# A change to a kernel

A Trainium2 kernel in raw Bass. Each change is traced through the code before it is run; then its result is given, and at the end why.

## The inputs

From the reference program:

~~~python
D_MODEL = 1024
BATCH = 1
SEQ = 256
DEPTH = 2
EPS = 1e-6
HG_HEADS = 4
HG_HEAD_DIM = 128
HG_DIM = HG_HEADS * HG_HEAD_DIM
GLA_HEADS = 4
GLA_DK = 64
GLA_DV = 128
GLA_KDIM = GLA_HEADS * GLA_DK
GLA_VDIM = GLA_HEADS * GLA_DV
GLA_RANK = 16
GLA_TAU = 16.0
LA_CHUNK = 64
NSA_HEADS = 8
NSA_KV_GROUPS = 2
NSA_REP = NSA_HEADS // NSA_KV_GROUPS
NSA_DH = 64
NSA_DIM = NSA_HEADS * NSA_DH
NSA_KV_DIM = NSA_KV_GROUPS * NSA_DH
CMP_STRIDE = 16
CMP_BLK = 2 * CMP_STRIDE
CMP_HID = 128
SLC_BLK = 64
N_SEL = 16
WIN = 512
Q_BLOCK = 128
ROPE_THETA = 500000.0
ROT_DIM = NSA_DH // 4
N_BRANCH = 3
FF_DIM = ((8 * D_MODEL // 3 + 255) // 256) * 256
IN_SPLITS = (HG_DIM, HG_DIM, HG_DIM, HG_DIM,
             GLA_KDIM, GLA_KDIM, GLA_VDIM, GLA_RANK, GLA_VDIM,
             NSA_DIM, NSA_KV_DIM, NSA_KV_DIM, NSA_KV_DIM, NSA_KV_DIM, NSA_KV_DIM, NSA_KV_DIM,
             3 * NSA_HEADS,
             N_BRANCH * D_MODEL)
IN_COLS = sum(IN_SPLITS)
CHUNK = 64
N_ODD = DEPTH // 2
def setup_inputs(seed=0):
    out = dict(first_inputs(seed))
    for name, value in second_inputs(seed + 1).items():
        if name != "x":
            out[name + "_2"] = value
    return out
def setup_inputs(seed=0):
    import zlib
    import numpy as np
    out = dict(_drawn_inputs(seed))
    spreads = {}
    factors = {'hg_lb': 2.908,
     'hg_norm_g': 4.204,
     'gla_norm_g': 3.474,
     'cmp_pos_k': 22.271,
     'pool_scale_2': 3.583,
     'rel_bias_2': 4.864,
     'ssm_conv_b_2': 5.849,
     'ssm_D_2': 3.702,
     'ssm_norm_w_2': 3.419,
     'moe_b_group_2': 17.644,
     'moe_b_expert_2': 22.626,
     'cmp_pos_v': 2.886,
     'norm2_g': 3.132}
    for name, (base, spread) in spreads.items():
        noise = np.random.default_rng([zlib.crc32(name.encode()), seed]).standard_normal(out[name].shape)
        drawn = base * np.exp(spread * noise) if base else spread * noise
        out[name] = __import__('jax').numpy.asarray(drawn.astype(out[name].dtype))
    for name, factor in factors.items():
        out[name] = (out[name] * factor).astype(out[name].dtype)
    return out
~~~

## The kernel

This version passes the check below. Parts that the changes do not touch are left out, as marked.

~~~python
from contextlib import ExitStack
import numpy as np
import concourse.bass as bass
from concourse import mybir
ALU = mybir.AluOpType
ACT = mybir.ActivationFunctionType
F32 = mybir.dt.float32
U32 = mybir.dt.uint32
AX_X = mybir.AxisListType.X
P = 128
T = 256
TT = T // P
D = 1024
KD = D // P
DEPTH = 2
EPS = 1e-6
NEG = -1e30
F32R = mybir.dt.float32r
BLOCKS = 8
UNIT = BLOCKS * P
RING = 4
BANK = 512
# ... lines 23 to 27 left out
NCMP = T // CMP_STRIDE - 1
ROT = NSA_DH // 4
# ... lines 30 to 39 left out
KS = SSM_IN // P
SSM_H, SSM_P, SSM_G, SSM_N, SSM_CONV = 32, 64, 8, 128, 4
KX = (SSM_IN + 2 * SSM_G * SSM_N) // P
E_G, E_PER = 4, 8
E_N = E_G * E_PER
# ... lines 45 to 108 left out
def stream_hybrid(w_in, w1k, w1v, br_hg, br_gla, br_nsa, w_out, wg, wu, wd):
    def cols(name):
# ... lines 111 to 121 left out
    for b, w in enumerate((br_hg, br_gla, br_nsa)):
        branch = feature(w)
# ... lines 124 to 144 left out
def constants():
# ... lines 146 to 148 left out
    upper = (s_ <= t_).astype(np.float32)
    ones = np.ones((P, P), np.float32)
    zeros = np.zeros((P, P), np.float32)
    rot = np.zeros((P, P), np.float32)
    half = ROT // 2
    for base in (0, NSA_DH):
# ... lines 155 to 162 left out
    for base in (0, NSA_DH):
# ... lines 164 to 192 left out
class Count:
    def __init__(self, sem):
        self.sem, self.n, self.base = sem, 0, 0
    def one(self):
# ... lines 197 to 206 left out
        self.dram, self.raw, self.high, self.low, self.raw_full = dram, raw, high, low, raw_full
# ... lines 208 to 218 left out
class Units:
# ... lines 220 to 233 left out
    def done(self, i):
        return self.ring.unit_done.sem, self.done0 + i + 1
# ... lines 236 to 238 left out
    def halves(self, i):
        s = (self.first + i) % RING
        return self.ring.high[:, s, :], self.ring.low[:, s, :]
    def scalar(self, act, i):
        if self.more[i]:
            s = (self.first + i) % RING
            act.wait_ge(*self.done(i))
            act.wait_ge(self.ring.raw_full[s], 16 * self.turn[i])
            self.ring.round_high(act, s).then_inc(self.ring.high_done.sem, 1)
    def vector(self, dve, i):
        if self.more[i]:
            dve.wait_ge(self.ring.high_done.sem, self.high0 + i + 1)
            self.ring.take_low(dve, (self.first + i) % RING).then_inc(self.ring.split.sem, 1)
# ... lines 252 to 261 left out
class Product:
# ... lines 263 to 287 left out
    def tensor(self, pe, x, j, only=None):
        b, before, done, tiles = self.pairs[j]
# ... lines 290 to 293 left out
        for m in range(tiles):
# ... lines 295 to 309 left out
            for k in range(self.kt):
                if blk % BLOCKS == 0 or (m == 0 and k == 0):
                    high, low = self.units.arrived(pe, blk // BLOCKS)
# ... lines 313 to 322 left out
        self.ps, self.read, self.done, self.first, self.n = ps, read, done, first, n
# ... lines 324 to 329 left out
def hybrid_and_moe(nc, stream, const_in, par1_in, lb_in, par2_in, ada_in, c_in, bias_in, tables_in, x_in, out):
    with ExitStack() as everywhere:
        def sem(name):
            return everywhere.enter_context(nc.semaphore(name))
        counts = []
        def signal(name):
            counts.append(Count(sem(name)))
            return counts[-1]
        def sb(name, shape, scope=everywhere, dt=F32):
            return scope.enter_context(nc.sbuf_tensor(name, shape, dt))
        ps = everywhere.enter_context(nc.psum_tensor("ps", [P, 8, BANK], F32))
        raw = sb("raw", [P, RING, UNIT])
        high = sb("high", [P, RING, UNIT], dt=F32R)
        low = sb("low", [P, RING, UNIT], dt=F32R)
# ... lines 344 to 350 left out
        sq = sb("sq", [P, KD, T])
# ... lines 352 to 358 left out
        def C(name, lo=0, n=None):
            at, w = CONST[name]
            tile, at = (const, at) if at < N_KEPT else (const1, at - N_KEPT)
            return tile[:, at + lo:at + lo + (w - lo if n is None else n)]
# ... lines 363 to 368 left out
        ident, ones = C("ident"), C("ones")
# ... lines 370 to 377 left out
        squares, summed, variance, deviation = (signal(n) for n in ("squares", "summed", "variance", "deviation"))
        to_pe, to_pe2, to_act, to_act2, to_dve, to_dve2, c_ready = (
            signal(n) for n in ("for_tensor", "for_tensor2", "for_scalar", "for_scalar2", "for_vector",
                                "for_vector2", "silu_of_c_ready"))
        pv_done, pt_ready, pt_done, score_done, prob_ready = (
            signal(n) for n in ("values_weighted", "transposed_ready", "transposed", "scores_done", "probs_ready"))
        def flat(a):
            return a.rearrange("p a b -> p (a b)")
# ... lines 386 to 389 left out
        def tell(ins, count):
            return ins.then_inc(count.sem, count.one())
# ... lines 392 to 436 left out
        def rms_norm(gain, shift=None, out=None, width=D):
            out, halves = (sq if out is None else out), out is not xT
            with new_block() as block:
                @block.scalar
                def _(act):
                    done = InOrder(act, act_step)
                    act.wait_ge(variance.sem, variance.base + 1)
                    tell(act.activation(stat[:, 1, :], stat[:, 0, :], ACT.Sqrt), deviation)
                    for k in range(0, KD if halves else 0, 2):
                        act.wait_ge(to_act.sem, to_act.base + k // 2 + 1)
# ... lines 447 to 452 left out
                def _(dve):
                    done = InOrder(dve, dve_step)
                    tell(dve.tensor_scalar(stat[:, 0, :], ps[:, 4, 0:T], 1.0 / width, EPS, ALU.mult, ALU.add), variance)
                    dve.wait_ge(deviation.sem, deviation.base + 1)
# ... lines 457 to 466 left out
        def low_half(dve, c, x):
            dve.wait_ge(to_dve.sem, to_dve.base + c + 1)
            dve.tensor_tensor(hl[:, 2 * c:2 * c + 2, :], x[:, 2 * c:2 * c + 2, :], hh[:, 2 * c:2 * c + 2, :].bitcast(F32),
                              ALU.subtract)
        def residual_product(n_units, kt, x, gate=None, mods=None):
# ... lines 472 to 521 left out
        with new_block() as block:
            @block.vector
            def _(dve):
# ... lines 525 to 529 left out
                dve.wait_ge(to_dve.sem, to_dve.base + 1)
# ... lines 531 to 533 left out
                dve.wait_ge(to_dve.sem, to_dve.base + 2)
# ... lines 535 to 541 left out
            def _(act):
                for c in range(KD // 2):
                    square_tiles(act, c)
                act.wait_ge(to_act.sem, to_act.base + 1)
                act.activation(lbw[:, 3, :], lbw[:, 1, :], ACT.Exp)
                tell(act.activation(lbw[:, 4, :], lbw[:, 2, :], ACT.Exp), to_dve)
                act.wait_ge(to_act.sem, to_act.base + 2)
# ... lines 549 to 567 left out
            def tensor(self, pe, p):
                _, prod, j = self.pairs[p]
                prod.tensor(pe, h, j)
            def scalar(self, act, p):
                name, prod, j = self.pairs[p]
                units = self.units(p)
                for i in units[:-1]:
                    self.w.scalar(act, i)
                if name in ("hq", "hog", "gog"):
                    dst = {"hq": hq, "hog": hog, "gog": gog}[name]
                    acc = prod.wait(act, j)
                    act.activation(dst[:, 2 * j:2 * j + 2, :], acc.rearrange("p (m t) -> p m t", m=2), ACT.Silu) \
                        .then_inc(prod.read(j), 1)
                self.w.scalar(act, units[-1])
            def vector(self, dve, p):
                name, prod, j = self.pairs[p]
                units = self.units(p)
                for i in units[:-1]:
                    self.w.vector(dve, i)
                if name not in ("hq", "hog", "gog"):
                    acc = prod.wait(dve, j)
                    acc3 = acc.rearrange("p (m t) -> p m t", m=2)
                    if name == "misc":
                        dve.tensor_copy(glr[0:GLA_RANK, :], acc[0:GLA_RANK, 0:T])
                        ins = dve.tensor_copy(glr[32:32 + 24, :], acc[32:32 + 24, 0:T])
                    elif name == "gq":
                        ins = dve.tensor_scalar(gq[:, :, :], acc3, GLA_DK ** -0.5, None, ALU.mult)
                    elif name in ("hi", "gv", "nvsw"):
                        dst = {"hi": hv, "gv": gv, "nvsw": vsw}[name]
                        ins = dve.tensor_copy(dst[:, :, j * 2 * P:(j + 1) * 2 * P], acc3)
                    else:
                        dst = {"hf": hf, "gk": gk, "nkc": qk[:, 4:6, :], "nks": qk[:, 6:8, :], "nkw": qk[:, 8:10, :],
                               "nq": qk[:, 0:4, :], "nvc": vc}[name]
                        ins = dve.tensor_copy(dst[:, 2 * j:2 * j + 2, :], acc3)
                    ins.then_inc(prod.read(j), 1)
                self.w.vector(dve, units[-1])
# ... lines 604 to 628 left out
        def prepare_hgrn(layer, proj, n):
# ... lines 630 to 632 left out
            with new_block() as block:
# ... lines 634 to 641 left out
                def _(dve):
# ... lines 643 to 646 left out
                    dve.wait_ge(to_dve.sem, to_dve.base + 1)
# ... lines 648 to 656 left out
                    dve.wait_ge(to_dve.sem, to_dve.base + 2)
# ... lines 658 to 663 left out
                def _(act):
                    log_sigmoid_tail(act, dist, (to_act.sem, to_act.base + 1), to_dve)
                    proj.scalar(act, mine[0])
                    act.wait_ge(to_act.sem, to_act.base + 2)
                    act.activation(flat(hk[:, :, :]), flat(hk[:, :, :]), ACT.Exp)
                    log_sigmoid_tail(act, dist, (to_act.sem, to_act.base + 3), to_dve)
                    for p in mine[1:]:
                        proj.scalar(act, p)
        def prepare_gla(proj, n):
            mine = proj.take(n)
            with new_block() as block:
# ... lines 675 to 690 left out
                def _(dve):
                    done = InOrder(dve, dve_step)
                    dve.wait_ge(to_dve.sem, to_dve.base + 1)
# ... lines 694 to 696 left out
                    dve.wait_ge(to_dve.sem, to_dve.base + 2)
# ... lines 698 to 707 left out
                def _(act):
                    for p in mine:
                        proj.scalar(act, p)
                    log_sigmoid_tail(act, W[:, 2, 0:2 * T], (to_act.sem, to_act.base + 1), to_dve2)
# ... lines 712 to 717 stand in the diff
            n = tiles * T
            fold = [W[:, 1, 0:n], W[:, 2, 0:n]]
            gh, gl = (rounded[:, i * 2 * BANK:(i + 1) * 2 * BANK].rearrange("p (t n) -> p t n", t=TT) for i in range(2))
            qf, kf = flat(q[:, :, :]), flat(k[:, :, :])
# ... lines 722 to 741 left out
            with new_block() as block:
# ... lines 743 to 746 left out
                def _(dve):
# ... lines 748 to 754 left out
                    def halves(a, lv):
# ... lines 756 to 782 left out
                    for step in range(LAST + 1):
# ... lines 784 to 786 left out
                            pick(step)
                        if step:
                            for p in mine[step - 1:step]:
# ... lines 790 to 813 stand in the diff
                def _(act):
                    act.wait_ge(g_turned.sem, g_turned.base + 1)
                    for t in range(TT):
                        ins = act.copy(gh[:, t, 0:wide], ps[:, t, 0:wide])
# ... lines 818 to 846 left out
                    act.wait_ge(pv_done.sem, pv_done.base + 1)
                    act.wait_ge(to_pe.sem, to_pe.base + LAST)
                    for i in range(2):
# ... lines 850 to 860 stand in the diff
                def _(pe):
                    for t in range(TT):
                        for f in range(tiles):
                            ins = pe.transpose(ps[:, t, f * P:(f + 1) * P], g[:, f, t * P:(t + 1) * P], ident)
# ... lines 865 to 911 left out
                    for h in range(4):
                        cols = slice(h * P, (h + 1) * P)
                        for t in range(TT):
# ... lines 915 to 920 left out
                            pe.matmul(o[:, 0:CHUNK], v[0:CHUNK, t, cols], first[0:CHUNK, i, :], start=(t == 0),
                                      stop=True, skip_group_check=True)
                            ins = pe.matmul(o[:, CHUNK:P], v[:, t, cols], scores[:, i, :], start=(t == 0), stop=True,
# ... lines 924 to 933 stand in the diff
            parts = ((0, P), (P, 3 * P))
            @block.tensor
            def _(pe):
# ... lines 937 to 959 left out
            def _(dve):
# ... lines 961 to 973 left out
                def normalise(i):
                    s = small[:, i % 2, :]
                    dve.wait_ge(to_dve.sem, to_dve.base + i + 1)
                    done(dve.reciprocal(s[:, 6:8], s[:, 4:6]))
                    if weight_of(i) is not None:
                        done(dve.tensor_tensor(s[:, 6:8], s[:, 6:8], weight_of(i), ALU.mult))
                    for t, (lo, hi) in enumerate(parts):
                        ins = dve.tensor_scalar(prob[i % 2][:, lo:hi], prob[i % 2][:, lo:hi], s[:, 6 + t:7 + t], None,
                                                ALU.mult)
                    tell(ins, prob_ready)
# ... lines 984 to 992 left out
            def _(act):
                def exponentials(i):
                    s = small[:, i % 2, :]
                    act.wait_ge(to_act.sem, to_act.base + i + 1)
# ... lines 997 to 1010 left out
        class Mix:
# ... lines 1012 to 1030 left out
            def tensor(self, pe, p):
                n, c = divmod(p, 3)
                if c < 2:
                    self.gate[n].tensor(pe, h, 0, only=c)
                else:
                    b = n // (KD // 2)
                    self.branch[n].tensor(pe, (yh[:, b, :, :], yl[:, b, :, :]), 0)
            def scalar(self, act, p):
                n, c = divmod(p, 3)
                w, i = self.units[p]
                if c == 1:
                    acc = self.gate[n].wait(act, 0)
                    if n >= 2:
                        self.branch[n - 2].after_read(act, 0)
                    act.activation(self.sig(n), acc, ACT.Tanh, scale=0.5).then_inc(self.gate[n].read(0), 1)
                w.scalar(act, i)
            def vector(self, dve, p):
                n, c = divmod(p, 3)
                w, i = self.units[p]
                if c == 2:
                    b, j = n // (KD // 2), n % (KD // 2)
                    acc = self.branch[n].wait(dve, 0)
                    self.gate[n].after_read(dve, 0)
                    m = flat((hk, hog)[j // 2][:, j % 2 * 2:j % 2 * 2 + 2, :])
                    if b == 0:
                        dve.scalar_tensor_tensor(m, self.sig(n), 1.0, acc, ALU.add, ALU.mult).then_inc(self.branch[n].read(0), 1)
                    else:
                        part = flat(hq[:, j % 2 * 2:j % 2 * 2 + 2, :])
                        dve.scalar_tensor_tensor(part, self.sig(n), 1.0, acc, ALU.add, ALU.mult).then_inc(self.branch[n].read(0), 1)
                        self.branch[n].after_read(dve, 0)
                        tell(dve.tensor_tensor(m, m, part, ALU.add), mixed)
                w.vector(dve, i)
# ... lines 1063 to 1071 left out
        def mix_rest(mix, turns):
# ... lines 1073 to 1089 left out
            with new_block() as block:
# ... lines 1091 to 1096 left out
                def _(dve):
                    for c in range(KD // 2):
                        dve.wait_ge(to_dve.sem, to_dve.base + c + 1)
# ... lines 1100 to 1103 left out
        def rope(mix, turns):
            mine = mix.take(turns)
            with new_block() as block:
# ... lines 1107 to 1123 left out
                def _(dve):
                    done = InOrder(dve, dve_step)
                    cos, sin = (C(n).unsqueeze(1).broadcast_to([P, 2, T]) for n in ("cos", "sin"))
                    for j in range(5):
                        x = qk[:, 2 * j:2 * j + 2, :]
                        turned = W[:, j % 2, 0:BANK].rearrange("p (m t) -> p m t", m=2)
                        dve.wait_ge(to_dve.sem, to_dve.base + j + 1)
# ... lines 1131 to 1138 left out
        def compress(w, mix, turns):
            cols = 2 * NCMP + 2
# ... lines 1141 to 1143 left out
            with new_block() as block:
# ... lines 1145 to 1149 left out
                def _(dve):
# ... lines 1151 to 1163 left out
                    for i in range(2):
                        dve.wait_ge(to_dve.sem, to_dve.base + i + 1)
# ... lines 1166 to 1178 left out
                    dve.wait_ge(to_dve.sem, to_dve.base + 3)
# ... lines 1180 to 1183 left out
                def _(pe):
                    for p in mine:
                        mix.tensor(pe, p)
                    for i in range(2):
                        pe.wait_ge(to_pe.sem, to_pe.base + i + 1)
                        halves = [w.arrived(pe, 2 * i + u) for u in range(2)]
# ... lines 1190 to 1207 left out
                def _(act):
                    for p in mine[:2]:
                        mix.scalar(act, p)
                    for i in range(2):
                        act.wait_ge(to_act.sem, to_act.base + i + 1)
# ... lines 1213 to 1215 left out
                    for i in range(2):
                        w.scalar(act, 2 * i)
                        act.wait_ge(to_act.sem, to_act.base + i + 3)
# ... lines 1219 to 1225 left out
        def compressed_probabilities(mix, turns):
# ... lines 1227 to 1232 left out
            with new_block() as block:
# ... lines 1234 to 1252 left out
                def _(dve):
# ... lines 1254 to 1270 left out
                    gate = gates[:, :, :].rearrange("p t (h k) -> p t h k", k=3)[:, :, :, 0]
# ... lines 1272 to 1348 left out
            def scalar(self, act):
                act.wait_ge(c_loaded, 16 * (self.layer + 1))
                tell(act.activation(self.c[:, :], self.c[:, :], ACT.Silu), c_ready)
            def vector(self, dve, upto):
                for i in range(self.dealt, min(upto, ADA)):
                    if i == 0:
                        dve.wait_ge(c_ready.sem, c_ready.base + 1)
                    dve.wait_ge(ada_full[i % 2], self.full0 + 16 * (i // 2 + 1))
                    r = self.rows[:, i % 2, :]
                    dve.scalar_tensor_tensor(r, r, 1.0, self.c[:, :], ALU.mult, ALU.mult,
                                             accum_out=self.now[:, i:i + 1]).then_inc(ada_used.sem, ada_used.one())
                    self.dealt = i + 1
# ... lines 1361 to 1408 left out
        for layer in range(DEPTH):
# ... lines 1410 to 1425 left out
            yh = sb(f"yh_{layer}", [P, 3, 4, T], branches, F32R)
            yl = sb(f"yl_{layer}", [P, 3, 4, T], branches, F32R)
            W = sb(f"W_{layer}", [P, 3, 4 * T], branches)
            scores = sb(f"scores_{layer}", [P, 8, CHUNK], branches)
            rounded = sb(f"rounded_{layer}", [P, 4 * BANK], branches, F32R)
            cstat = sb(f"cstat_{layer}", [P, 4, 16], branches)
# ... lines 1432 to 1443 left out
            proj = Projections()
# ... lines 1445 to 1491 left out
        def gate(l, i):
# ... lines 1493 to 1547 left out
        def pool_and_chunk_attention():
# ... lines 1549 to 1560 left out
            with new_block() as block:
# ... lines 1562 to 1584 left out
                def _(act):
                    act.dma_start(flat(bias[:, :, :]), bias_in).then_inc(bias_loaded, 16)
# ... lines 1587 to 1593 left out
            def values(pe, hd):
                lo = hd % 2 * ATT_DH
                pe.wait_ge(pt_ready.sem, pt_ready.base + hd + 1)
# ... lines 1597 to 1602 left out
            def act_after(act, i):
                if 4 <= i < ATT_H:
                    act.wait_ge(pv_done.sem, pv_done.base + i - 3)
                if i == ATT_H:
                    act.wait_ge(pv_done.sem, pv_done.base + ATT_H)
# ... lines 1608 to 1632 left out
        def route(dve, l, between):
# ... lines 1634 to 1658 left out
            dve.wait_ge(to_dve.sem, to_dve.base + 1)
# ... lines 1660 to 1670 left out
            dve.wait_ge(to_dve.sem, to_dve.base + 2)
# ... lines 1672 to 1689 left out
        def mixture(l):
# ... lines 1691 to 1695 left out
            eye = sb(f"eye_{l}", [E_N, E_N], moe, F32R)
# ... lines 1697 to 1702 left out
            with new_block() as block:
# ... lines 1704 to 1707 left out
                def _(pe):
# ... lines 1709 to 1718 left out
                    def down(j):
                        pe.wait_ge(hidden_done.sem, hidden_done.base + j // 2 + 1)
                        halves = w.arrived(pe, down_at(j))
# ... lines 1722 to 1727 left out
                    def spread(p):
                        if p >= 2:
                            pe.wait_ge(weighed.sem, weighed.base + p - 1)
                        for i in range(2):
                            o = ps[:, 2 + p % 2, i * T:(i + 1) * T]
                            one = eye[:, 2 * p + i:2 * p + i + 1].broadcast_to([E_N, P])
                            pe.matmul(o, one, comb_h[:, :], start=True, stop=False)
                            ins = pe.matmul(o, one, comb_l[:, :], start=False, stop=True)
                        tell(ins, spread_done)
# ... lines 1737 to 1760 left out
                def _(act):
# ... lines 1762 to 1774 left out
                    act.wait_ge(to_act.sem, to_act.base + 1)
                    tell(act.activation(gexp, gexp, ACT.Exp), to_dve)
                    for s in range(E_N + LAG):
# ... lines 1778 to 1780 left out
                        if s < E_N:
                            w.scalar(act, up_at(s))
                            if s == 0:
                                act.wait_ge(to_act.sem, to_act.base + 2)
# ... lines 1785 to 1855 left out
        steps_ready, sums_done, sums_read, x_ready, x_turned, x_scaled, decays_ready = (
# ... lines 1857 to 1861 left out
        def mamba():
# ... lines 1863 to 1865 left out
            inner = mb.enter_context(ExitStack())
            xbc = sb("xbc", [P, KX, T], inner)
            xdt = sb("xdt", [P, TT, SSM_IN], inner)
            dt = sb("dt", [P, TT, SSM_H], inner)
            a = sb("a", [P, TT, SSM_H], inner)
# ... lines 1871 to 1880 stand in the diff
            seg = sb("seg", [P, 4, 3 * P], inner)
            yt = stat[:, 0:2, :]
            rstd = sb("rstd", [P, 2, 2, TT, 2], inner)
            cv = sq[:, 0:4, :].rearrange("p (a b) t -> p a b t", a=2)
            w = ring.claim(2 * KS)
            prod = Product(w, 0, KX, KD, banks)
            wz = ring.claim(KS)
            prod_z = Product(wz, 0, KS, KD, z_banks)
# ... lines 1889 to 1891 left out
            with new_block() as block:
# ... lines 1893 to 1896 left out
                def _(pe):
                    for t in range(TT):
                        for k in range(KD):
                            ins = pe.matmul(ps[:, 4, t * SSM_H:(t + 1) * SSM_H], hT[:, k, t * P:(t + 1) * P],
                                            P2("w_dt")[:, k * SSM_H:(k + 1) * SSM_H], start=(k == 0), stop=(k == KD - 1))
                    tell(ins, to_dve)
                    def running_sums():
                        pe.wait_ge(steps_ready.sem, steps_ready.base + 1)
# ... lines 1905 to 1913 stand in the diff
                        if c4 == 0:
                            pe.wait_ge(sums_read.sem, sums_read.base + 1)
                        for n in (2 * c4, 2 * c4 + 1):
# ... lines 1917 to 1929 left out
                def _(dve):
                    done = InOrder(dve, dve_step)
                    dve.tensor_scalar(ahead[:, :], C("upper", 0, P), 1.0, -NEG, ALU.subtract, ALU.mult)
                    dve.wait_ge(to_dve.sem, to_dve.base + 1)
# ... lines 1934 to 1936 left out
                    tell(dve.tensor_copy(soft[:, :], flat(dt[:, :, :])), to_act)
                    def time_steps():
                        dve.wait_ge(to_dve2.sem, to_dve2.base + 2)
                        done(dve.scalar_tensor_tensor(flat(dt[:, :, :]), flat(dt[:, :, :]), 0.0, soft[:, :], ALU.max,
# ... lines 1941 to 1959 stand in the diff
                        tell(dve.tensor_tensor(
                            xdt[:, t, c4 * BANK:(c4 + 1) * BANK].rearrange("p (h n) -> p h n", n=SSM_P),
                            ps[:, 4 + n % 4, :].rearrange("p (h n) -> p h n", n=SSM_P),
                            dt[:, t, c4 * heads:(c4 + 1) * heads].unsqueeze(2).broadcast_to([P, heads, SSM_P]),
# ... lines 1964 to 1986 left out
                            scale_x(j - 4)
                            scale_x(j - 3)
                @block.scalar
# ... lines 1990 to 1997 stand in the diff
                        acc = prod.wait(act, j)
                        if j >= 2:
                            act.wait_ge(x_ready.sem, x_ready.base + j - 1)
# ... lines 2001 to 2008 left out
                            ins = act.activation(xbc[:, c, :], cv[:, j % 2, m, :], ACT.Silu,
                                                 bias=P2("conv_b")[:, c:c + 1])
# ... lines 2011 to 2017 stand in the diff
            z = lambda g: spare[g % 6]
            sums_at = ps[:, 5, 0:TT * SSM_G].rearrange("p (t g) -> p t g", t=TT)
            with new_block() as block:
# ... lines 2021 to 2024 left out
                def _(pe):
                    def group(g):
                        if g:
                            pe.wait_ge(cb_read.sem, cb_read.base + g)
                        B, Cm = xbc[:, KS + g, :], xbc[:, KS + SSM_G + g, :]
                        pe.matmul(ps[:, 4, 0:T], B[:, 0:P], Cm, start=True, stop=True)
                        tell(pe.matmul(ps[:, 4, T:T + P], B[:, P:T], Cm[:, P:T], start=True, stop=True), cb_done)
# ... lines 2032 to 2039 stand in the diff
                        ct, lo = h // 2, h % 2 * SSM_P
                        if ct >= 2 and h % 2 == 0:
# ... lines 2042 to 2044 left out
                        cols = slice(h * SSM_P, (h + 1) * SSM_P)
                        pe.matmul(o, xdt[:, 0, cols], seg[:, h % 4, 0:T], start=True, stop=False)
                        tell(pe.matmul(o[:, P:T], xdt[:, 1, cols], seg[:, h % 4, T:T + P], start=False, stop=True), y_done)
                    def variances(b):
                        if b:
                            pe.wait_ge(scaled.sem, scaled.base + b)
                        for g in (2 * b, 2 * b + 1):
                            pe.wait_ge(squares.sem, squares.base + g + 1)
# ... lines 2053 to 2057 left out
                    def spread(b):
                        pe.wait_ge(rstd_done.sem, rstd_done.base + b + 1)
                        for g in range(2):
                            for t in range(TT):
                                ins = pe.matmul(ps[:, 5, g * T + t * P:g * T + (t + 1) * P],
# ... lines 2063 to 2073 stand in the diff
                            if (hd + 2) % per == 0:
                                group((hd + 2) // per)
                            running_sum(hd + 2)
                        outputs(hd)
                        if i == 1 and g + 1 < SSM_G:
                            prod_z.tensor(pe, h, g + 1, only=0)
                        if i == 3 and g + 1 < SSM_G:
# ... lines 2081 to 2089 stand in the diff
                def _(dve):
                    done = InOrder(dve, dve_step)
                    def weights(hd):
# ... lines 2093 to 2097 left out
                        dve.wait_ge(exp_done.sem, exp_done.base + hd + 1)
                        tell(dve.tensor_tensor(seg[:, hd % 4, :], seg[:, hd % 4, :], cbm[:, g % 2, :], ALU.mult), m_ready)
                    def silu_z(g):
                        acc = prod_z.wait(dve, g)
                        dve.wait_ge(gate_ready.sem, gate_ready.base + g + 1)
                        zg = flat(z(g))
                        ins = dve.scalar_tensor_tensor(zg, zg, 1.0, acc, ALU.add, ALU.mult)
                        ins.then_inc(prod_z.read(g), 1)
# ... lines 2106 to 2114 left out
                    def means(b):
                        dve.wait_ge(summed.sem, summed.base + b + 1)
                        tell(dve.tensor_scalar(rstd[:, b % 2, 0, :, :], sums_at[:, :, 2 * b:2 * b + 2], EPS, None, ALU.add),
                             variance)
                    def reciprocals(b):
                        dve.wait_ge(deviation.sem, deviation.base + b + 1)
                        tell(dve.reciprocal(rstd[:, b % 2, 1, :, :], rstd[:, b % 2, 0, :, :]), rstd_done)
                    def normalise(b):
                        dve.wait_ge(spread_done.sem, spread_done.base + b + 1)
                        dve.wait_ge(gated_.sem, gated_.base + 4 * b + 4)
                        for g in range(2):
                            for m in range(2):
                                c, zt = 4 * b + 2 * g + m, z(2 * b + g)[:, m, :]
                                ins = dve.scalar_tensor_tensor(zt, zt, P2("ssm_norm")[:, c:c + 1],
                                                               ps[:, 5, g * T:(g + 1) * T], ALU.mult, ALU.mult)
                        tell(ins, scaled)
                    def rest_of_z(g):
# ... lines 2132 to 2144 stand in the diff
                            wz.vector(dve, 2 * g + 1)
                            silu_z(g)
                        if hd % 2 and hd >= 3:
                            gated(hd // 2 - 1)
                        if g % 2 and g >= 3:
# ... lines 2150 to 2167 stand in the diff
                        rest_of_z(g)
                @block.scalar
                def _(act):
                    def exponentials(hd):
                        act.wait_ge(bc_done.sem, bc_done.base + hd + 1)
                        if hd >= 4:
                            act.wait_ge(y_done.sem, y_done.base + hd - 3)
# ... lines 2175 to 2178 left out
                    def tanh_z(g):
                        acc = prod_z.wait(act, g)
                        if g >= 6:
                            act.wait_ge(z_split.sem, z_split.base + g - 5)
                        tell(act.activation(flat(z(g)), acc, ACT.Tanh, scale=0.5), gate_ready)
# ... lines 2184 to 2188 left out
                    def deviations(b):
                        act.wait_ge(variance.sem, variance.base + b + 1)
                        tell(act.activation(rstd[:, b % 2, 0, :, :], rstd[:, b % 2, 0, :, :], ACT.Sqrt), deviation)
                    def round_z(b):
# ... lines 2193 to 2215 stand in the diff
                    deviations(3)
                    round_z(3)
            inner.close()
# ... lines 2219 to 2291 left out
~~~

## The check

Each version is built for the chip and then run in the instruction-level simulator with its race detector on. The run must end, and the outputs must be finite and agree with the reference within bounds. A version can fail by a data race, a semaphore race, a deadlock, NaN or inf, wrong values, a read of memory that it has not written, or a refusal by the build. The simulator fills memory that was never written with NaN and refuses most reads of bytes that still belong to an earlier tile.

## Change 1, to the kernel above

~~~diff
--- before.py
+++ after.py
@@ -712,6 +712,7 @@
         g_turned, g_high, g_low, sums_ready, sums_taken, decays_taken, late_scores = (
             signal(n) for n in ("gates_turned", "gates_rounded", "gates_split", "gate_sums_ready", "gate_sums_taken",
                                 "decays_taken", "late_scores_copied"))
+        rstd_ready, rstd_spread = signal("head_rstd_ready"), signal("head_rstd_spread")
         def linear_attention(q, k, v, g, tiles, dk, gate, gain, branch, decays, proj, n_steps, n_tail):
             taken = list(proj.take(n_steps + n_tail))
             mine, tail = taken[:n_steps], taken[n_steps:]
@@ -790,24 +791,27 @@
                                 proj.vector(dve, p)
                     for p in mine[LAST:]:
                         proj.vector(dve, p)
+                    dve.wait_ge(pv_done.sem, pv_done.base + 1)
+                    for h in range(4):
+                        cols = slice(h % 2 * T, (h % 2 + 1) * T)
+                        ins = dve.scalar_tensor_tensor(W[:, 1, h * T:(h + 1) * T], ps[:, 4 + h // 2, cols],
+                                                       gain[:, h:h + 1], gate[:, h, :], ALU.mult, ALU.mult)
+                    done(ins)
                     dve.wait_ge(summed.sem, summed.base + 1)
-                    for i in range(2):
-                        ins = dve.tensor_scalar(W[:, 0, i * BANK:(i + 1) * BANK], ps[:, 6 + i, :], 1.0 / 128, EPS,
-                                                ALU.mult, ALU.add)
-                    tell(ins, variance)
+                    tell(dve.tensor_scalar(cstat[:, 0, 0:8], ps[:, 6, 0:8], 1.0 / 128, EPS, ALU.mult, ALU.add), variance)
+                    dve.wait_ge(deviation.sem, deviation.base + 1)
+                    tell(dve.reciprocal(cstat[:, 1, 0:8], cstat[:, 0, 0:8]), rstd_ready)
                     for p in tail[:1]:
                         proj.vector(dve, p)
-                    dve.wait_ge(deviation.sem, deviation.base + 1)
-                    done(dve.reciprocal(W[:, 0, :], W[:, 0, :]))
-                    for h in range(4):
-                        ins = dve.scalar_tensor_tensor(
-                            W[:, 1, h * T:(h + 1) * T], ps[:, 4 + h // 2, h % 2 * T:(h % 2 + 1) * T],
-                            gain[:, h:h + 1], W[:, 0, h * T:(h + 1) * T], ALU.mult, ALU.mult)
-                    done(ins)
-                    tell(dve.tensor_tensor(W[:, 1, :], W[:, 1, :], flat(gate[:, :, :]), ALU.mult), to_act)
-                    dve.wait_ge(to_dve.sem, to_dve.base + 1)
-                    dve.tensor_tensor(flat(yl[:, branch, :, :]), W[:, 1, :], flat(yh[:, branch, :, :]).bitcast(F32),
-                                      ALU.subtract)
+                    dve.wait_ge(rstd_spread.sem, rstd_spread.base + 1)
+                    for i in range(2):
+                        half = W[:, 1, i * BANK:(i + 1) * BANK]
+                        tell(dve.tensor_tensor(half, half, ps[:, 6 + i, :], ALU.mult), to_act)
+                    for i in range(2):
+                        dve.wait_ge(to_dve.sem, to_dve.base + i + 1)
+                        c = slice(2 * i, 2 * i + 2)
+                        dve.tensor_tensor(flat(yl[:, branch, c, :]), W[:, 1, i * BANK:(i + 1) * BANK],
+                                          flat(yh[:, branch, c, :]).bitcast(F32), ALU.subtract)
                     for p in tail[1:]:
                         proj.vector(dve, p)
                 @block.scalar
@@ -850,11 +854,12 @@
                         ins = act.activation(flat(sq[:, 2 * i:2 * i + 2, :]), ps[:, 4 + i, :], ACT.Square)
                     tell(ins, squares)
                     act.wait_ge(variance.sem, variance.base + 1)
-                    tell(act.activation(W[:, 0, :], W[:, 0, :], ACT.Sqrt), deviation)
+                    tell(act.activation(cstat[:, 0, 0:8], cstat[:, 0, 0:8], ACT.Sqrt), deviation)
                     for p in tail[:1]:
                         proj.scalar(act, p)
-                    act.wait_ge(to_act.sem, to_act.base + 1)
-                    tell(act.copy(flat(yh[:, branch, :, :]), W[:, 1, :]), to_dve)
+                    for i in range(2):
+                        act.wait_ge(to_act.sem, to_act.base + i + 1)
+                        tell(act.copy(flat(yh[:, branch, 2 * i:2 * i + 2, :]), W[:, 1, i * BANK:(i + 1) * BANK]), to_dve)
                     for p in tail[1:]:
                         proj.scalar(act, p)
                 @block.tensor
@@ -924,10 +929,21 @@
                                             skip_group_check=True)
                     tell(ins, pv_done)
                     pe.wait_ge(squares.sem, squares.base + 1)
-                    for i in range(2):
-                        ins = pe.matmul(ps[:, 6 + i, :], ones, flat(sq[:, 2 * i:2 * i + 2, :]), start=True, stop=True)
+                    for h in range(4):
+                        for t in range(TT):
+                            ins = pe.matmul(ps[:, 6, 2 * h + t:2 * h + t + 1], sq[:, h, t * P:(t + 1) * P], ones[:, 0:1],
+                                            start=True, stop=True)
                     tell(ins, summed)
-                    for p in tail:
+                    for p in tail[:1]:
+                        proj.tensor(pe, p)
+                    pe.wait_ge(rstd_ready.sem, rstd_ready.base + 1)
+                    for h in range(4):
+                        for t in range(TT):
+                            ins = pe.matmul(ps[:, 6 + h // 2, h % 2 * T + t * P:h % 2 * T + (t + 1) * P],
+                                            cstat[:, 1, 2 * h + t:2 * h + t + 1].broadcast_to([P, P]), ident,
+                                            start=True, stop=True)
+                    tell(ins, rstd_spread)
+                    for p in tail[1:]:
                         proj.tensor(pe, p)
         def attention(block, items, q_of, k_of, add_of, weight_of, small, prob, turned, values, act_after,
                       dve_after, beside=None):
@@ -1871,10 +1887,10 @@
             nacs = sb("minus_sums", [P, TT, SSM_H], inner)
             rate = sb("rate", [P, SSM_H], inner)
             soft = sb("soft", [P, TT * SSM_H], inner)
-            sums = sb("sums", [2 * SSM_H, 3 * P], inner)
-            halves = sb("sums_halves", [2 * SSM_H, 3 * P], inner, F32R)
-            eye = sb("eye_heads", [2 * SSM_H, SSM_H], inner, F32R)
-            a2 = sb("a_twice", [P, TT, 2, SSM_H], inner)
+            sums = sb("sums", [SSM_H, 3 * P], inner)
+            sumh = sb("sums_high", [SSM_H, 3 * P], inner, F32R)
+            suml = sb("sums_low", [SSM_H, 3 * P], inner, F32R)
+            eye = sb("eye_heads", [SSM_H, SSM_H], inner, F32R)
             ident_r = sb("ident_rounded", [P, P], inner, F32R)
             ahead = sb("ahead_neg", [P, P], inner, F32R)
             cbm = sb("cbm", [P, 2, 3 * P], inner)
@@ -1905,9 +1921,8 @@
                         pe.matmul(ps[:, 5, 0:SSM_H], C("upper", 0, P), a[:, 0, :], start=True, stop=True)
                         pe.matmul(ps[:, 5, SSM_H:2 * SSM_H], ones, a[:, 0, :], start=True, stop=False)
                         pe.matmul(ps[:, 5, SSM_H:2 * SSM_H], C("upper", 0, P), a[:, 1, :], start=False, stop=True)
-                        two = [flat(a2[:, t, :, :]) for t in range(TT)]
-                        pe.matmul(ps[0:2 * SSM_H, 6, 0:T], two[0], C("upper"), start=True, stop=False)
-                        tell(pe.matmul(ps[0:2 * SSM_H, 6, P:T], two[1], C("upper", 0, P), start=False, stop=True),
+                        pe.matmul(ps[0:SSM_H, 6, 0:T], a[:, 0, :], C("upper"), start=True, stop=False)
+                        tell(pe.matmul(ps[0:SSM_H, 6, P:T], a[:, 1, :], C("upper", 0, P), start=False, stop=True),
                              sums_done)
                     def turn(c4):
                         pe.wait_ge(x_ready.sem, x_ready.base + 2 * c4 + 2)
@@ -1941,19 +1956,15 @@
                                                       ALU.add))
                         for t in range(TT):
                             ins = dve.scalar_tensor_tensor(a[:, t, :], dt[:, t, :], -1.0, rate[:, :], ALU.mult, ALU.mult)
-                        done(ins)
-                        for i in range(2):
-                            ins = dve.tensor_copy(a2[:, :, i, :], a[:, :, :])
                         tell(ins, steps_ready)
                     def keep_sums():
                         dve.wait_ge(sums_done.sem, sums_done.base + 1)
                         dve.tensor_scalar(flat(nacs[:, :, :]), ps[:, 5, 0:2 * SSM_H], -1.0, None, ALU.mult)
-                        dve.tensor_copy(sums[:, 0:T], ps[0:2 * SSM_H, 6, 0:T])
-                        tell(dve.tensor_copy(sums[:, T:T + P], ps[0:2 * SSM_H, 6, P:T]), sums_read)
+                        dve.tensor_copy(sums[:, 0:T], ps[0:SSM_H, 6, 0:T])
+                        tell(dve.tensor_copy(sums[:, T:T + P], ps[0:SSM_H, 6, P:T]), sums_read)
                     def rest_of_sums():
                         dve.wait_ge(decays_ready.sem, decays_ready.base + 1)
-                        low = slice(SSM_H, 2 * SSM_H)
-                        dve.tensor_tensor(halves[low, :], sums[low, :], halves[low, :].bitcast(F32), ALU.subtract)
+                        dve.tensor_tensor(suml[:, :], sums[:, :], sumh[:, :].bitcast(F32), ALU.subtract)
                     def scale_x(n):
                         c4, t = rounds[n]
                         dve.wait_ge(x_turned.sem, x_turned.base + n + 1)
@@ -1990,8 +2001,7 @@
                 def _(act):
                     log_sigmoid_tail(act, soft[:, :], (to_act.sem, to_act.base + 1), to_dve2)
                     tell(act.activation(rate[:, :], P2("a_log"), ACT.Exp), to_dve2)
-                    for i in range(2):
-                        act.copy(eye[i * SSM_H:(i + 1) * SSM_H, :], ident[i * SSM_H:(i + 1) * SSM_H, i * SSM_H:(i + 1) * SSM_H])
+                    act.copy(eye[:, :], ident[0:SSM_H, 0:SSM_H])
                     act.copy(ident_r[:, :], ident)
                     for j in range(KX // 2):
                         w.scalar(act, 2 * j)
@@ -2011,7 +2021,7 @@
                         tell(ins, x_ready)
                         if j == 2:
                             act.wait_ge(sums_read.sem, sums_read.base + 1)
-                            tell(act.copy(halves[:, :], sums[:, :]), decays_ready)
+                            tell(act.copy(sumh[:, :], sums[:, :]), decays_ready)
             per = SSM_H // SSM_G
             sqz = sq[:, 0:4, :].rearrange("p (g m) t -> p g m t", g=2)
             spare = [hT[:, 2 * i:2 * i + 2, :] for i in range(4)] + [sq[:, 4 + 2 * i:6 + 2 * i, :] for i in range(2)]
@@ -2032,8 +2042,9 @@
                     def running_sum(h):
                         if h >= 2:
                             pe.wait_ge(exp_done.sem, exp_done.base + h - 1)
-                        o, one = ps[:, 6 + h % 2, :], eye[:, h:h + 1].broadcast_to([2 * SSM_H, P])
-                        pe.matmul(o[:, 0:3 * P], one, halves[:, :], start=True, stop=False)
+                        o, one = ps[:, 6 + h % 2, :], eye[:, h:h + 1].broadcast_to([SSM_H, P])
+                        pe.matmul(o[:, 0:3 * P], one, sumh[:, :], start=True, stop=False)
+                        pe.matmul(o[:, 0:3 * P], one, suml[:, :], start=False, stop=False)
                         tell(pe.matmul(o.rearrange("p (a t) -> p a t", a=2)[:, :, 0:P], ident_r[:, :],
                                        ahead[:, :].unsqueeze(1).broadcast_to([P, 2, P]), start=False, stop=True), bc_done)
                     def outputs(h):
@@ -2063,11 +2074,11 @@
                                                 rstd[:, b % 2, 1, t, g:g + 1].broadcast_to([P, P]), ident,
                                                 start=True, stop=True)
                         tell(ins, spread_done)
+                    prod_z.tensor(pe, h, 0, only=0)
+                    prod_z.tensor(pe, h, 0, only=1)
                     group(0)
                     running_sum(0)
                     running_sum(1)
-                    prod_z.tensor(pe, h, 0, only=0)
-                    prod_z.tensor(pe, h, 0, only=1)
                     for hd in range(SSM_H):
                         g, i = divmod(hd, per)
                         if hd + 2 < SSM_H:
@@ -2081,9 +2092,8 @@
                             prod_z.tensor(pe, h, g + 1, only=1)
                         if i == 3 and g % 2 == 0 and g:
                             variances(g // 2 - 1)
-                        if i == 1 and g % 2 == 0 and g >= 4:
-                            spread(g // 2 - 2)
-                    spread(SSM_G // 2 - 2)
+                        if i == 2 and g % 2 and g >= 3:
+                            spread((g - 3) // 2)
                     variances(SSM_G // 2 - 1)
                     spread(SSM_G // 2 - 1)
                 @block.vector
@@ -2132,13 +2142,12 @@
                         dve.wait_ge(z_rounded.sem, z_rounded.base + g + 1)
                         dve.tensor_tensor(zl[:, 2 * g:2 * g + 2, :], z(g), zh[:, 2 * g:2 * g + 2, :].bitcast(F32),
                                           ALU.subtract).then_inc(z_split.sem, z_split.one())
+                    wz.vector(dve, 0)
+                    wz.vector(dve, 1)
+                    silu_z(0)
                     for hd in range(SSM_H):
                         g, i = divmod(hd, per)
                         weights(hd)
-                        if hd == 1:
-                            wz.vector(dve, 0)
-                            wz.vector(dve, 1)
-                            silu_z(0)
                         if i == 3 and g + 1 < SSM_G:
                             wz.vector(dve, 2 * g + 2)
                         if i == 1 and g:
@@ -2150,18 +2159,16 @@
                             b = (g - 3) // 2
                             if i == 0:
                                 means(b)
+                            if i == 1:
+                                reciprocals(b)
                             if i == 3:
-                                reciprocals(b)
-                        if g % 2 == 0 and g >= 4:
-                            if i == 2:
-                                normalise(g // 2 - 2)
-                        if g % 2 and g >= 5 and i % 2 == 0:
-                            rest_of_z(g - 5 + i // 2)
+                                normalise(b)
+                        if g % 2 == 0 and g >= 4 and i % 2:
+                            rest_of_z(g - 4 + i // 2)
                     gated(KS - 1)
-                    normalise(2)
-                    means(3)
                     for g in (4, 5):
                         rest_of_z(g)
+                    means(3)
                     reciprocals(3)
                     normalise(3)
                     for g in (6, 7):
@@ -2193,23 +2200,21 @@
                         act.wait_ge(scaled.sem, scaled.base + b + 1)
                         for g in (2 * b, 2 * b + 1):
                             tell(act.copy(zh[:, 2 * g:2 * g + 2, :], z(g)), z_rounded)
+                    wz.scalar(act, 0)
+                    wz.scalar(act, 1)
+                    tanh_z(0)
                     for hd in range(SSM_H):
                         g, i = divmod(hd, per)
                         exponentials(hd)
-                        if hd == 1:
-                            wz.scalar(act, 0)
-                            wz.scalar(act, 1)
-                            tanh_z(0)
                         if i == 3 and g + 1 < SSM_G:
                             wz.scalar(act, 2 * g + 2)
                         if i == 1 and g:
                             wz.scalar(act, 2 * g + 1)
                             tanh_z(g)
-                        if i == 2 and g:
                             square_z(g - 1)
-                        if i == 1 and g % 2 and g >= 3:
+                        if i == 0 and g % 2 and g >= 3:
                             deviations((g - 3) // 2)
-                        if i == 3 and g % 2 == 0 and g >= 4:
+                        if i == 0 and g % 2 == 0 and g >= 4:
                             round_z(g // 2 - 2)
                     square_z(SSM_G - 1)
                     round_z(2)
~~~

### Trace

1. Hunks in order.
- 712: two signals, `rstd_ready` and `rstd_spread`.
- 790 (Vector): `W[:, 1]` = banks 4/5 × gain × gate after `pv_done`. Statistics shrink to `cstat[:, 0:2, 0:8]` from `ps[:, 6, 0:8]`. Two half products with banks 6/7, two `to_act`, two `to_dve` waits.
- 850 (Scalar): Sqrt on `cstat`; copies to `yh` in halves.
- 924 (Tensor): eight one-column matmuls into bank 6, `tail[:1]`, eight spreading matmuls into banks 6/7, the other tails.
- 1871 to 2011: `sums` goes from 64 rows to 32; `halves` becomes `sumh` and `suml`; `a2` goes.
- 2032: `running_sum` has three matmuls.
- 2063 to 2193: the first z pair moves to the front; `spread`, `reciprocals`, `normalise`, `rest_of_z`, `square_z`, `deviations`, `round_z` move.

2. Head statistics. For h, t the stationary operand is `sq[:, h, t*P:(t+1)*P]` and the moving operand `ones[:, 0:1]`. The output has one row per token, summed over the 128 features. Columns 2h+t run 0 to 7, and each is a single `start=True, stop=True` matmul. The Trainium skill says `start` clears bits and not data, so the seven earlier columns survive. Vector reads `ps[:, 6, 0:8]` after `summed`: all written.

3. Spread. `cstat[:, 1, 2h+t]` broadcast as stationary against `ident` gives out[m, n] = cstat[n], the token's factor on every partition. Destinations: h=0 gives bank 6 columns 0:128 and 128:256; h=3 gives bank 7 columns 256:384 and 384:512. This matches `W[:, 1, i*BANK:...]` against `ps[:, 6+i, :]`. Bank 6 is overwritten only after `rstd_ready`, which follows Vector's read of the sums. `cstat` is `[P, 4, 16]`, so index 1, 0:8 is inside.

4. Can the tail deadlock? Tensor: `summed`, `tail[0]`, wait `rstd_ready`. Vector raises `rstd_ready` before `proj.vector(tail[0])`, and needs only `deviation`, which Scalar raises before `proj.scalar(tail[0])`. `Units.scalar(i)` waits `done(i)` and then refills that slot, so it serves a later unit, not the one Tensor is using. No cycle. Counts: two `to_act` against base+1, +2; two `to_dve` against base+1, +2.

5. `W[:, 1]` is now written straight after `pv_done` rather than after `deviation`. It is `fold[0]` earlier. Could Scalar or Tensor still read it? The value products close the score chain, so Tensor's earlier reads are complete. Most of Scalar's lines ahead of its `pv_done` wait are left out, so its uses of `fold`, if any, are not shown. `done(ins)` then orders Vector's own read of `half`. Operands: one PSUM input, one SBUF input and an SBUF pointer scalar, legal on Vector.

6. Is `gate` complete by then? `hog` and `gog` are written by Scalar's Silu in `proj.scalar`. Earlier the read followed `deviation`, hence all of Scalar's `mine`. Now the wait right before it is for `pv_done` from Tensor. The projection order and the turns are left out, so whether a gate pair is still being written is not settled here.

7. Banks 4/5: after `pv_done` Scalar runs `act.activation(flat(sq...), ps[:, 4 + i, :], ACT.Square)` and Vector reads `ps[:, 4 + h // 2, cols]`. No semaphore orders the two readers. Both only read, so no value depends on the order. The Trainium skill, however, says two engines on one bank and quadrant in the same cycle collide on the chip, reads against reads included. Whether the simulator's detector reports two reads is not shown; a detector of unordered accesses ordinarily needs a write. This stays the main exposure.

8. Mamba sums. `a[:, t, :]` has 32 columns, so the output is `ps[0:32, 6, ...]`. The first matmul starts columns 0:256 and the second adds to 128:256. `sums[:, 0:T]` and `sums[:, T:T+P]` fill all 384 columns. `sumh` is copied after `sums_read`; `suml` is subtracted after `decays_ready`. Both are read in the next block. `eye` is 32×32, copied from `ident[0:32, 0:32]`. `running_sum` contracts over 32 rows: high with start, low, then the 128-row mask with stop. The sum high+low equals the old 64-row contraction. Removing `a2` removes only its own `done(ins)`; `steps_ready` now rides on the t=1 write, and the t=0 write is earlier on a FIFO engine.

9. First z pair. Tensor: units 0 and 1, then `group(0)`. Scalar: `wz.scalar(0)`, `(1)`, `tanh_z(0)`. Vector: `wz.vector(0)`, `(1)`, `silu_z(0)`. None needs bank 4, 6 or 7 work. `z(0)` is `hT[:, 0:2, :]`, read by Tensor only in the preceding block's printed lines. Closed.

10. Chain for b=0, with four heads a group. `square_z(1)` at hd=9; `variances(0)` on Tensor at hd=11; `means(0)` and `deviations(0)` at hd=12; `reciprocals(0)` at hd=13; `spread(0)` at hd=14 (g=3, i=2); `normalise(0)` at hd=15; `round_z(0)` at hd=16; `rest_of_z(0)` at hd=17, `rest_of_z(1)` at 19. Each wait names work at a lower head, or the same head earlier in the chain. Tensor at hd=14 needs `exp_done` for head 14 and `m_ready` for head 14, both ahead of the waits at 15. `square_z(1)` needs `gated(3)`, which Vector does at hd=9 after `silu_z(2)`; Scalar's `tanh_z(2)` precedes `square_z`. No cycle.

11. Does the earlier `square_z(2)` overwrite a live slot? `sqz` has two group slots. `square_z(2)` runs at hd=13; `deviations(0)` at hd=12 has already waited for `variance`, hence `summed`, hence Tensor's read of groups 0 and 1. Likewise `square_z(4)` at 21 after `deviations(1)` at 20, and `square_z(6)` at 29 after 28. The move to i==0 keeps the order.

12. Bank 5 and z reuse. `variances(1)` at hd=19 waits `scaled` for `normalise(0)`, so spread columns are read first. `tanh_z(6)` at hd=25 waits `z_split` 1, met at hd=17; `tanh_z(7)` waits 2, met at 19. `rest_of_z` order: 0, 1 (g=4), 2, 3 (g=6), 4, 5, 6, 7. `round_z` supplies z_rounded 2, 4, 6, 8 in that order.

13. End. b=2: `variances(2)` at 27, `means` 28, `reciprocals` 29, `spread(2)` 30, `normalise(2)` 31. Then Vector does `gated(15)`; Scalar `square_z(7)`, `round_z(2)`; Vector `rest_of_z(4)`, `(5)`, `means(3)`; Scalar `deviations(3)`. Tensor's `variances(3)` needs squares 8 and scaled 3, both present. Each of b=0..3 is spread once. It ends.

14. Weighing: arithmetic and waits close. Left are the two unordered readers of banks 4/5 (step 7) and the unseen gate order (step 6), neither a certain failure. The riskiest new access that closes is the earlier `square_z`, by `deviations` at i == 0. The forecast is a pass, with a bank conflict or race as the alternative.

Verdict before the run: it passes the check (chance of passing: 66 in 100).

### Result

The version failed with a data race.

~~~text
PsumBankConflict: PSUM bank conflict (core 0): Activation READ(ps) and the earlier DVE READ(ps) both use PSUM bank 4, partitions 0-31, and nothing orders them: the earlier instruction is DVE instruction #105 and engine Activation is only synchronized with DVE instructions through #103.
Prior Instruction I-896 : DVE TensorScalarPtr out=[dt.float32@W_0_set+1280:[[3072, 128], [1, 256]]] in=[dt.float32@ps_set+2304:[[4096, 128], [1, 256]], dt.float32@par1_set+17:[[506, 128], [1, 1]], dt.float32@hog_0_set+256:[[1024, 128], [1, 256]]] op0=AluOpType.mult reverse0=False op1=AluOpType.mult reverse1=False apply_transpose=False is_tensor_scalar_addr=False is_scalar_tensor_tensor=True is_tensor_tensor_scan=False negate_second_output=False 
Current Instruction I-1008 : ACT Activation wait:S[for_tensor]>=8 out=[dt.float32@sq_set:[[2048, 128], [1, 512]]] in=[dt.float32@ps_set+2048:[[4096, 128], [1, 512]], 0, 1, 0] func=ActivationFunctionType.Square 
~~~

## Trying a fix

Step 7 found this: the message's DVE READ (#105, `ps` offset 2304, h = 1) and `ACT.Square` both use bank 4, with Activation synchronized only through #103. A repair must order these readers; Vector can wait for `squares`, which Scalar raises after both bank reads.

~~~diff
--- before.py
+++ after.py
@@ -792,5 +792,5 @@
                     for p in mine[LAST:]:
                         proj.vector(dve, p)
-                    dve.wait_ge(pv_done.sem, pv_done.base + 1)
+                    dve.wait_ge(squares.sem, squares.base + 1)
                     for h in range(4):
                         cols = slice(h % 2 * T, (h % 2 + 1) * T)
~~~

Scalar waits for `pv_done` and squares banks 4 and 5 before raising `squares`, so Vector's products now follow both the Tensor writes and the Scalar reads. The gate order of step 6 closes too. No count changes, and the old code already waited for the later `summed`, so no new cycle appears. The remaining risk is a second fault in the Mamba reordering, hidden so far; its printed waits close, so a pass is likely. Chance of passing: 84 in 100.

The patched version passed the check.

The run confirms that Vector's wait on `squares` removes the conflict and that the remaining hunks pass together; none was run alone, nor was the version run on a chip. The patch cures the fault and keeps change 1. It gives up overlapping Vector's products with the Squares, even on different banks; one signal per Square would keep some of it. "The gate order of step 6 closes too" rests on left-out lines placing Scalar's gate pairs before its Squares.

## Why change 1 failed

The deciding rule, from the Trainium skill's PSUM page: two engines on one bank and quadrant must be ordered, reads against reads included.

Before change 1 Vector's products stood after its `deviation` wait. Scalar raised that after `variance`, itself behind `summed` and `squares`, so the Squares had finished. Change 1 put the products behind `pv_done`, which the Squares also wait for, and nothing ordered the two engines after it.

A chip would be harmed if the reads overlap: the page measures ScalarE-read with VectorE-read raising `PSUM_COLLISION`, with mostly wrong data for the readers. This kernel was not run there.

The trace in hindsight. Step 7 found the exact pair and kept it as the main exposure, but discounted it: "Both only read, so no value depends on the order", and "a detector of unordered accesses ordinarily needs a write". The page that the step cites says the opposite of the first claim, since colliding reads return wrong data. The second was assumed from ordinary race detectors, although the step had just cited the rule that counts reads against reads.

Step 14 repeated the slip by calling it "neither a certain failure" and forecasting a pass. Asking what ordered the old read would have shown that the move puts it ahead of both waits that ordered it, on `summed` and on `deviation`.

Step 6's suspicion, gates written late by Scalar, is not named by the message. The patched version's wait on `squares` also puts Vector's gate reads behind every Silu that Scalar issued before its Squares. The head trips recounted in steps 10 to 13 hold.

To carry over. When a change moves a PSUM access, or drops a wait before it, list the other engines' accesses to the same bank and quadrant and find the chain of semaphores that orders each pair. Two reads by Scalar and Vector need an order just as a write would.
